# A change to a kernel

A Trainium2 kernel in raw Bass. Each change is traced through the code before it is run; then its result is given, and at the end why.

## The inputs

From the reference program:

~~~python
D_MODEL = 1024
BATCH = 1
SEQ = 256
DEPTH = 2
D_MIX = D_MODEL
POOL_WIDTH = D_MIX // 4
POOL_WINDOWS = (2, 4, 8, 16)
POOL_GROUP = POOL_WIDTH // len(POOL_WINDOWS)
QK_NOPE = 128
QK_ROPE = 64
V_HEAD = 128
ATTN_WIDTH = D_MIX - POOL_WIDTH
N_HEADS = ATTN_WIDTH // V_HEAD
Q_LORA = 384
KV_LORA = 256
IN_WIDTH = POOL_WIDTH + Q_LORA + KV_LORA + QK_ROPE
ROPE_THETA = 10000.0
Q_BLOCK = 128
N_EXPERTS = 64
TOP_K = 8
N_GROUPS = 8
TOPK_GROUPS = 4
D_EXPERT = D_MODEL // 4
ROUTED_SCALE = 2.5
DISPATCH_BLOCK = 256
DEEPNORM_ALPHA = (2.0 * DEPTH) ** 0.25
DEEPNORM_BETA = (8.0 * DEPTH) ** -0.25
LN_EPS = 1e-5
RMS_EPS = 1e-6
kernel_name = "hybrid_pool_mla_moe_deepnorm_adaln"
_drawn_inputs = setup_inputs
def setup_inputs(seed: int = 0) -> dict:
    key = jax.random.key(seed)
    ks = jax.random.split(key, 26)
    L, D, E, F = DEPTH, D_MODEL, N_EXPERTS, D_EXPERT
    def nrm(k, shape, scale):
        return jax.random.normal(k, shape, jnp.float32) * scale
    return {
        "x": nrm(ks[0], (BATCH, SEQ, D), 1.0),
        "c": nrm(ks[1], (BATCH, D), 1.0),
        "positions": (jnp.arange(SEQ, dtype=jnp.int32)[None, :]
                      + jax.random.randint(ks[2], (BATCH, 1), 0, 4096, dtype=jnp.int32)),
        "w_ada": nrm(ks[3], (L, D, 6 * D), D ** -0.5),
        "b_ada": nrm(ks[4], (L, 6 * D), 0.01),
        "w_in": nrm(ks[5], (L, D, IN_WIDTH), D ** -0.5),
        "q_norm_g": 1.0 + nrm(ks[6], (L, Q_LORA), 0.01),
        "kv_norm_g": 1.0 + nrm(ks[7], (L, KV_LORA), 0.01),
        "w_uq": nrm(ks[8], (L, Q_LORA, N_HEADS * (QK_NOPE + QK_ROPE)), Q_LORA ** -0.5),
        "w_ukv": nrm(ks[9], (L, KV_LORA, N_HEADS * (QK_NOPE + V_HEAD)), KV_LORA ** -0.5),
        "w_pool": nrm(ks[10], (L, len(POOL_WINDOWS), POOL_GROUP, POOL_GROUP), POOL_GROUP ** -0.5),
        "pool_scale": 1.0 + nrm(ks[11], (L, POOL_WIDTH), 0.1),
        "w_out": nrm(ks[12], (L, D_MIX, D), DEEPNORM_BETA * D_MIX ** -0.5),
        "ln1_g": 1.0 + nrm(ks[13], (L, D), 0.01),
        "ln1_b": nrm(ks[14], (L, D), 0.01),
        "w_router": nrm(ks[15], (L, D, E), D ** -0.5),
        "router_bias": nrm(ks[16], (L, E), 0.01),
        "w_exp_gate": nrm(ks[17], (L, E, D, F), D ** -0.5),
        "w_exp_up": nrm(ks[18], (L, E, D, F), D ** -0.5),
        "w_exp_down": nrm(ks[19], (L, E, F, D), DEEPNORM_BETA * F ** -0.5),
        "w_sh_gate": nrm(ks[20], (L, D, F), D ** -0.5),
        "w_sh_up": nrm(ks[21], (L, D, F), D ** -0.5),
        "w_sh_down": nrm(ks[22], (L, F, D), DEEPNORM_BETA * F ** -0.5),
        "ln2_g": 1.0 + nrm(ks[23], (L, D), 0.01),
        "ln2_b": nrm(ks[24], (L, D), 0.01),
    }
def setup_inputs(seed=0):
    import zlib
    import numpy as np
    out = dict(_drawn_inputs(seed))
    spreads = {}
    factors = {'q_norm_g': 7.072, 'kv_norm_g': 4.11}
    for name, (base, spread) in spreads.items():
        noise = np.random.default_rng([zlib.crc32(name.encode()), seed]).standard_normal(out[name].shape)
        drawn = base * np.exp(spread * noise) if base else spread * noise
        out[name] = __import__('jax').numpy.asarray(drawn.astype(out[name].dtype))
    for name, factor in factors.items():
        out[name] = (out[name] * factor).astype(out[name].dtype)
    return out
~~~

## The kernel

This version passes the check below. Parts that the changes do not touch are left out, as marked.

~~~python
from contextlib import ExitStack
import numpy as np
import concourse.bass as bass
from concourse import mybir
P = 128
F32 = mybir.dt.float32
F32R = mybir.dt.float32r
I32 = mybir.dt.int32
ALU = mybir.AluOpType
ACT = mybir.ActivationFunctionType
AX_X = mybir.AxisListType.X
NT = 2
T = NT * P
D = 1024
KT = D // P
L = 2
# ... lines 17 to 19 left out
QL, KVL, ROPE, NOPE, VH = 384, 256, 64, 128, 128
# ... lines 21 to 25 left out
E, NG, TOPG, TOPK = 64, 8, 4, 8
F = 256
FT = F // P
PAIR_UNIT = P // 2
QUAD_UNIT = P // 4
CYCLE = 8
CYCLES = E // CYCLE
ROUNDS = 3
RING = 4
# ... lines 35 to 39 left out
ADA_W = 2048
# ... lines 41 to 43 left out
TWO_PI_PARTS = (6.28125, 0.0019350051879882812, 3.0199159819567396e-07)
# ... lines 45 to 52 stand in the diff
C_MASK = C_ID + P
C_UP = C_MASK + 3 * P
# ... lines 55 to 57 left out
C_LT = C_FREQ + HALF
C_KEY = C_LT + NG * NG
C_KEYC = C_KEY + E
C_NUM = C_KEYC + 1
C_ORDER = C_NUM + 1
C_WEIGHT = C_ORDER + E
C_STEP = C_WEIGHT + E
C_N = C_STEP + T // QUAD_UNIT
# ... lines 66 to 90 left out
    key = (E - 1 - e) + np.where(e < RING, (RING - e) * 2.0 ** 20, 0.0)
# ... lines 92 to 100 left out
    first = band[:, :P, :].transpose(1, 0, 2).reshape(P, -1)
    second = band[:, P:, P:].transpose(1, 0, 2).reshape(P, -1)
    return c, np.ascontiguousarray(np.concatenate([first, second], axis=1).astype(np.float32))
def decoder_trunk(nc, x, c, positions, w_ada, b_ada, w_in, q_norm_g, kv_norm_g, w_uq, w_ukv, w_pool,
                  pool_scale, w_out, ln1_g, ln1_b, w_router, router_bias, w_exp_gate, w_exp_up,
                  w_exp_down, w_sh_gate, w_sh_up, w_sh_down, ln2_g, ln2_b, consts_dram, band_dram, out):
    mod_dram = nc.dram_tensor("mod_rows", (L, 6 * D), F32, kind="Internal").ap()
    ds = bass.ds
    with ExitStack() as ctx:
        ctx.enter_context(nc.allow_non_contiguous_dma(reason="short vectors laid on partitions"))
        def sb(name, cols, dt=F32, rows=P):
            return ctx.enter_context(nc.sbuf_tensor(name, [rows, cols], dt))
        def sem(name):
            return ctx.enter_context(nc.semaphore(name))
        ring = sb("ring", RING * SLOT_W)
        w1_at = -(-nc.sbuf_base // 32) * 32
        w1 = sb("w1", KT * D)
        hx = nc.alloc_sbuf_tensor_at("hx", [P, 2 * NT * D], F32R, offset=w1_at)
# ... lines 119 to 124 stand in the diff
        rows = sb("rows", 5 * D)
        temp = sb("temp", 2 * D)
        const = sb("const", C_N)
        modl = sb("modl", 2 * KT)
# ... lines 129 to 134 stand in the diff
        xT3 = xT[:, :].rearrange("p (k t) -> p k t", k=KT)
        t3 = temp[:, :].rearrange("p (j d) -> p j d", j=NT)
        g_row, lng_row, lnb_row, sc_row, sh_row = (rows[:, i * D:(i + 1) * D] for i in range(5))
        win3 = w1[:, 0:KT * INW].rearrange("p (k n) -> p k n", k=KT)
        wout3 = w1[:, :].rearrange("p (k n) -> p k n", k=KT)
        uq3 = w2[:, 0:3 * H * QW].rearrange("p (k n) -> p k n", k=3)
        ukv3 = ring[:, ADA_BUFS * ADA_W:ADA_BUFS * ADA_W + 2 * H * 256].rearrange("p (k n) -> p k n", k=2)
        router3 = router_sb[:, :].rearrange("p (k e) -> p k e", k=KT)
# ... lines 143 to 148 stand in the diff
            return ring[:, s * SLOT_W:s * SLOT_W + KT * F].rearrange("p (k f) -> p k f", k=KT)
        def up_w(s):
            return ring[:, s * SLOT_W + KT * F:s * SLOT_W + 2 * KT * F].rearrange("p (k f) -> p k f", k=KT)
        def down_w(s):
            return ring[:, s * SLOT_W + 2 * KT * F:(s + 1) * SLOT_W].rearrange("p (k d) -> p k d", k=FT)
# ... lines 154 to 184 left out
        mt = [0]
# ... lines 186 to 192 stand in the diff
        S = scat[:, T + 2 * D:].rearrange("p (j n) -> p j n", j=NT)
        hx_hi, hx_lo = (hx[:, i * NT * D:(i + 1) * NT * D].rearrange("p (j d) -> p j d", j=NT) for i in range(2))
# ... lines 195 to 197 left out
        midT = moe(FT * P).rearrange("p (k n) -> p k n", k=FT)
        R = moe(NT * E).rearrange("p (j e) -> p j e", j=NT)
# ... lines 200 to 208 stand in the diff
        Rc = moe(NT * 4).rearrange("p (j g) -> p j g", j=NT)
        gslot = moe(1)
        shmid = hTb[:, 0:4, :].rearrange("p k n -> p (k n)").rearrange("p (k t) -> p k t", k=FT)
        rbias = moe(E)
        assert mt[0] <= W2_W, mt
        shsil = temp[:, 1536:2048]
        def rt(i, n=NT * E):
            return temp[:, i:i + n]
        score = rt(0).rearrange("p (j e) -> p j e", j=NT)
# ... lines 218 to 223 left out
        G = rt(256).rearrange("p (j e) -> p j e", j=NT)
        sel = rt(640).rearrange("p (j e) -> p j e", j=NT)
# ... lines 226 to 230 left out
        kweighted = temp[0:1, 1160:1160 + E]
# ... lines 232 to 234 left out
        key = rt(1260, E)
# ... lines 236 to 241 stand in the diff
        eps_rms = small[:, 5:6]
        bn = small[:, 16:40].rearrange("p (j s) -> p j s", j=NT)
        mv = small[:, 40:44].rearrange("p (j s) -> p j s", j=NT)
        std = small[:, 44:46]
        rstd = small[:, 46:48]
# ... lines 247 to 260 left out
        ps = ctx.enter_context(nc.psum_tensor("ps", [P, 8, 512], F32))
        acc3 = ps[:, 0:4, :].rearrange("p (j h) n -> p j h n", j=NT)
        MOD_BANK = (7, 4, 7)
# ... lines 264 to 266 left out
        rope_ready layer_ready xT_done xT_ready win_in proj_done projA_ready projD_ready ssq_ready std_ready
# ... lines 268 to 274 stand in the diff
        ident_ready gates_split hi_copied hx_ready G_ready gT_done dve_link waits_passed dist_ready""".split()
# ... lines 276 to 278 left out
        gu_landed = [[sem(f"gu_landed{half}_{i}") for i in range(RING // 2)] for half in range(2)]
        down_landed = [sem(f"down_landed{i}") for i in range(RING // 2)]
        def passed(eng):
            eng.sem_inc(s["waits_passed"], 1)
        def btab_value(eng, r):
            return eng.value_load(btab[0:1, ds(r, 1)], min_val=B0, max_val=MAXB)
# ... lines 285 to 290 left out
        def start_counts(eng, counts="", twice="", ones=()):
# ... lines 292 to 298 left out
        def _(sp):
# ... lines 300 to 319 left out
            def lay(w, l):
                return w[ds(l, 1)]
# ... lines 322 to 327 left out
            def load_down(l, slots, experts):
                for slot, e in zip(slots, experts):
                    sp.dma_start(down_w(slot), w_exp_down[ds(l, 1), ds(e, 1)].rearrange("a b (k p) d -> p (a b k) d", p=P)).then_inc(down_landed[slot // 2], 16)
            def row(dst, src, sm_):
                sp.dma_start(dst, src.to_broadcast([P, D])).then_inc(sm_, 16)
            def load_w_in(l):
                src = lay(w_in, l).rearrange("a (k p) n -> p (a k) n", p=P)
# ... lines 335 to 341 stand in the diff
                ada_bias(l, 0)
# ... lines 343 to 366 left out
                sp.dma_start(wout3, lay(w_out, l).rearrange("a (k p) n -> p (a k) n", p=P)).then_inc(s["wout_in"], 16)
                sp.dma_start(router3, lay(w_router, l).rearrange("a (p k) e -> p (a k) e", k=KT)).then_inc(s["router_in"], 16)
# ... lines 369 to 371 left out
                store_mod(l, 1)
# ... lines 373 to 380 stand in the diff
                    load_gate_up(l, half, (0, 1), (0, 1))
                load_down(l, (0, 1), (0, 1))
                sp.wait_ge(s["pv_ready"], (l + 1) * H)
                sp.dma_start(gate_w(3), lay(w_sh_gate, l).rearrange("a (p k) f -> p (a k) f", k=KT)).then_inc(s["sh_landed"], 16)
                sp.dma_start(up_w(3), lay(w_sh_up, l).rearrange("a (p k) f -> p (a k) f", k=KT)).then_inc(s["sh_landed"], 16)
                sp.dma_start(down_w(3), lay(w_sh_down, l).rearrange("a (k p) d -> p (a k) d", p=P)).then_inc(s["sh_landed"], 16)
# ... lines 387 to 427 left out
        def _(pe):
            mm = nc.tensor.matmul
            tr = nc.tensor.transpose
            start_counts(pe, "gu_half_done gu_done midT_done ST_done scat_done", "gath_done gT_done down_done",
                         [s["sh_free"], *ada_used])
            pe.wait_ge(s["consts_in"], 16)
# ... lines 434 to 439 stand in the diff
                    pe.wait_ge(ada_landed[t % ADA_BUFS], (l * ADA_USES + t // ADA_BUFS + 1) * 16)
                    passed(pe)
                    for g in range(4):
# ... lines 443 to 449 stand in the diff
                    last = tr(ps[:, 6, k * P:(k + 1) * P], mod_val[0][:, k * P:(k + 1) * P], ident)
# ... lines 451 to 571 left out
                for h in range(H):
# ... lines 573 to 579 left out
                    mm(ps[:, h, P:2 * P], v[0], PT[:, h % 2, P:2 * P], start=True, stop=False)
# ... lines 581 to 638 stand in the diff
                        for part in (hx_hi, hx_lo):
                            last = mm(ps[:, B_0 + half, :], S[:, j, :], part[:, j, q],
                                      start=j == 0 and part is hx_hi, stop=j == NT - 1 and part is hx_lo)
                    last.then_inc(s["gath_done"], 1)
# ... lines 643 to 649 left out
                def turned(b):
# ... lines 651 to 669 stand in the diff
                        unit = P // len(slots)
# ... lines 671 to 675 left out
                        with pe.Fori(begin, end) as b:
# ... lines 677 to 679 left out
                            for kt in range(KT):
# ... lines 681 to 685 left out
                                for g, k in enumerate(slots):
                                    last = mm(ps[unit * g:unit * g + unit, B_F, :].rearrange("p (q f) -> p q f", q=2),
# ... lines 688 to 694 stand in the diff
                            for f in range(FT):
# ... lines 696 to 716 left out
                            for half in range(2):
                                if half == 1:
                                    pe.wait_ge(s["y1_ready"], b + 1)
                                for j in range(NT):
                                    for part in (y_hi, y_lo):
                                        last = mm(acc3[:, j, half, :], ST[:, j * P:(j + 1) * P],
                                                  part[:, half * 512:(half + 1) * 512], start=False, stop=True,
                                                  skip_group_check=True)
                            last.then_inc(s["scat_done"], 1)
                last = btab_value(pe, CYCLES * ROUNDS)
                pe.wait_ge(s["hT_ready"], (last + l + 1) * 2)
# ... lines 728 to 740 stand in the diff
                    fn(xT3[:, kt, :], ps[:, 4 + kt // 2, (kt % 2) * T:(kt % 2 + 1) * T], ACT.Identity,
                       scale=modl[:, KT + kt:KT + kt + 1], bias=modl[:, kt:kt + 1]).then_inc(s["xT_ready"], 1)
                act.wait_ge(s["proj_done"], l + 1)
                fn(proj3[:, 0, :].rearrange("p (b n) -> p b n", b=2), ps[:, 0:2, 0:HW], ACT.Copy).then_inc(s["projA_ready"], 1)
# ... lines 745 to 783 left out
                for h in range(H):
# ... lines 785 to 789 left out
                    fn(PT[:, h % 2, :], ps[:, h, 0:3 * P], ACT.Copy).then_inc(s["PT_ready"], 1)
# ... lines 791 to 814 stand in the diff
                    fn(G_sb[:, half * 512:(half + 1) * 512], ps[:, B_0 + half, :], ACT.Copy).then_inc(s["G_ready"], 1)
                def gathered_T(b, half):
# ... lines 817 to 829 stand in the diff
                        act.wait_ge(s["gu_done"], b + 1)
                        act.wait_ge(s["mid_ready"], b)
                        fn(sil, ps[:, B_F, 0:F], ACT.Silu).then_inc(s["sil_ready"], 1)
                        for half in range(2):
# ... lines 834 to 840 stand in the diff
            start_counts(pool, "S_ready rc_ready dist_ready")
            eng.memset(eps_ln, LN_EPS)
# ... lines 843 to 849 stand in the diff
                    eng.tensor_tensor(S.rearrange("p j (g n) -> p j g n", g=n), iota,
                                      Rc[:, :, 0:n].unsqueeze(3).to_broadcast(shape), ALU.subtract).then_inc(s["dist_ready"], 1)
# ... lines 852 to 870 stand in the diff
                    end = btab_value(pool, i * ROUNDS)
                    for rd in range(ROUNDS):
                        begin, end = end, btab_value(pool, i * ROUNDS + rd + 1)
                        copies = l * (CYCLES * ROUNDS) + i * ROUNDS + rd
                        experts = [placed(pool, i * CYCLE + 2 * rd + g) for g in range(2 if rd < 2 else 4)]
# ... lines 876 to 884 left out
                        last.then_inc(s["rc_ready"], 1)
# ... lines 886 to 897 stand in the diff
            links = [0, 0]
# ... lines 899 to 904 left out
            v.tensor_copy(btab[0:1, CYCLES * ROUNDS:CYCLES * ROUNDS + 1], ubase).then_inc(s["table_ready"], 1)
# ... lines 906 to 924 left out
            dve.wait_ge(s["rope_ready"], 1)
# ... lines 926 to 936 stand in the diff
                    if part == 1:
                        dve.wait_ge(s["mod1_summed"], l + 1)
                    else:
                        dve.wait_ge(ada_used[(part * KT + KT - 1) % ADA_BUFS], l * ADA_USES + (part * KT + KT - 1) // ADA_BUFS + 2)
                    dve.wait_ge(s["bias_in"], (l * 3 + part + 1) * 64)
# ... lines 942 to 1021 left out
                def norm_stats(which, j):
                    for half in range(2):
                        q = slice(half * 512, (half + 1) * 512)
                        if which == 0:
                            dve.wait_ge(s["mix_done"], (l * NT + j) * 2 + half + 1)
                        link(v.tensor_tensor(t3[:, j, q], acc3[:, j, half, :], g_row[:, q], ALU.mult))
                        link(v.scalar_tensor_tensor(t3[:, j, q], x3[:, j, q], ALPHA, t3[:, j, q], ALU.mult, ALU.add))
                        ins = v.bn_stats(bn[:, j, 6 * half:6 * half + 6], t3[:, j, q])
                    link(ins, own=True)
                    v.bn_aggr(mv[:, j, :], bn[:, j, :]).then_inc(s["ln_stats"], 1)
# ... lines 1032 to 1054 stand in the diff
                link(v.tensor_scalar(score, score, 1.0, None, ALU.add))
# ... lines 1056 to 1083 left out
                for j in range(NT):
                    ins = v.match_replace(sel[:, j, :], top8[:, j, :], masked[:, j, :], -3e38)
# ... lines 1086 to 1114 stand in the diff
                link(v.tensor_reduce(kcnt, kabove, AX_X, ALU.add))
# ... lines 1116 to 1120 left out
                link(v.tensor_tensor_scan(kcum, ones[0:1, 0:CYCLES * ROUNDS], kmax, ubase, ALU.mult, ALU.add))
# ... lines 1122 to 1133 stand in the diff
                    for g in range(4):
                        q = slice(g * QUAD_UNIT, (g + 1) * QUAD_UNIT)
                        parts_of_gate = ps[q, B_T, P:P + 16].rearrange("p (s g) -> p g s", g=4)
                        v.tensor_reduce(gslot[q, :], parts_of_gate[:, g, :], AX_X, ALU.add)
                    return v.tensor_copy(ST.rearrange("p (j n) -> p j n", j=NT),
                                         ps[:, B_T, 0:2 * (P + 16)].rearrange("p (j n) -> p j n", j=NT)[:, :, 0:P])
# ... lines 1140 to 1146 left out
                with dve.Fori(0, CYCLES * ROUNDS) as r:
                    begin, end = blocks(dve, r)
                    with dve.Fori(begin, end) as b:
# ... lines 1150 to 1160 left out
                        turned(b + 1).then_inc(s["ST_ready"], 1)
                total = btab_value(dve, CYCLES * ROUNDS)
                dve.wait_ge(s["scat_done"], total)
                dve.wait_ge(s["hT_ready"], (total + l + 1) * 2)
                dve.wait_ge(s["rows2_in"], (l + 1) * 48)
# ... lines 1166 to 1175 stand in the diff
def kernel(**inputs):
# ... lines 1177 to 1189 left out
~~~

## The check

Each version is built for the chip and then run in the instruction-level simulator with its race detector on. The run must end, and the outputs must be finite and agree with the reference within bounds. A version can fail by a data race, a semaphore race, a deadlock, NaN or inf, wrong values, a read of memory that it has not written, or a refusal by the build. The simulator fills memory that was never written with NaN and refuses most reads of bytes that still belong to an earlier tile. The race detector takes semaphore waits and drains, with what follows from them, as order. Queue order serves between TensorE's matmuls and transposes, except in the row-tile case below; on another engine it does not order a compute instruction's write after an earlier compute instruction's read, whatever the distance. It also counts as data races, when nothing orders them, two engines on one PSUM bank and 32-partition quadrant, reads included; two matmuls from different row tiles of one tiling mode into one bank and quadrant; and two Pool instructions in which different Q7 cores both read or both write the same 16 partitions, the cores being counted from each operand's start partition. A wait on an engine's compute instruction covers its earlier compute instructions. Most reads of SBUF or PSUM bytes last written under another tensor's name are refused, padding included.

## Change 1, to the kernel above

~~~diff
--- before.py
+++ after.py
@@ -45,8 +45,7 @@
 MAGIC = 12582912.0
 SLOT_W = 3 * KT * F
 WIN_FIRST = 3
-DVE_LINKS = 93
-W2_W = 4448
+W2_W = 3456
 B0 = 1
 MAXB = B0 + L * CYCLES * (2 * (T // PAIR_UNIT) + T // QUAD_UNIT)
 C_ID = 0
@@ -119,6 +118,7 @@
         w2_at = -(-nc.sbuf_base // 32) * 32
         w2 = sb("w2", W2_W)
         scat = ctx.enter_context(nc.sbuf_tensor("scat", [P, T + 2 * D + NT * P], F32R))
+        idg = ctx.enter_context(nc.sbuf_tensor("idg", [P, 8 + P + 8], F32R))
         router_sb = sb("router_sb", KT * E)
         x_sb = sb("x_sb", NT * D)
         xT = sb("xT", KT * T)
@@ -129,6 +129,7 @@
         c32 = sb("c32", KT * 32)
         small = sb("small", 112)
         colv = sb("colv", 8)
+        colm = sb("colm", 6 * KT)
         btab = sb("btab", CYCLES * ROUNDS + 1, I32, 1)
         otab = sb("otab", E, I32, 1)
         x3 = x_sb[:, :].rearrange("p (j d) -> p j d", j=NT)
@@ -143,6 +144,7 @@
         ident = const[:, C_ID:C_ID + P]
         mask = const[:, C_MASK:C_MASK + 3 * P]
         upper = const[:, C_UP:C_UP + P]
+        steady = const[:, C_MASK:C_MASK + 4 * P]
         ones = const[:, C_ONE:C_ONE + P]
         freq = const[:, C_FREQ:C_FREQ + HALF]
         def gate_w(s):
@@ -186,7 +188,6 @@
         def moe(n):
             mt[0] += n
             return w2[:, mt[0] - n:mt[0]]
-        h2p = moe(NT * D).rearrange("p (j d) -> p j d", j=NT)
         hTb = moe(KT * P).rearrange("p (k n) -> p k n", k=KT)
         ST = scat[:, 0:T]
         y_hi, y_lo = scat[:, T:T + D], scat[:, T + D:T + 2 * D]
@@ -200,9 +201,6 @@
         ghl_at = w2_at + 4 * mt[0]
         moe(2 * NT * E)
         G2 = nc.alloc_sbuf_tensor_at("G2", [P, 2 * NT * E], F32R, offset=ghl_at)[:, :].rearrange("p (s j e) -> p s j e", s=2, j=NT)
-        idg_at = w2_at + 4 * mt[0]
-        moe(8 + P + 8)
-        idg = nc.alloc_sbuf_tensor_at("idg", [P, 8 + P + 8], F32R, offset=idg_at)
         TW = 8 + P
         turn_by = (idg[:, 8:8 + TW], idg[:, 0:TW])
         slot_gates = [idg[:, a:a + 8].rearrange("p (s g) -> p s g", s=2) for a in (8 + P, 0)]
@@ -236,6 +234,8 @@
         above = rt(1324, E)
         place = rt(1388, E)
         ecol = rt(1452, 3)
+        g1_col, b1_col, sc2_col, sh2_col, gain_col, offset_col = (colm[:, i * KT:(i + 1) * KT] for i in range(6))
+        warm = small[:, 109:110]
         posi = small[:, 0:2].bitcast(I32)
         posf = small[:, 2:4]
         eps_ln = small[:, 4:5]
@@ -268,7 +268,7 @@
         lat_ready krp_ready band_in tm_done tm_ready lat_done latT_ready krT_done krT_ready vec_in wpool_in pool_done
         pool_ready w2_in jobs_done jobsA_ready jobsD_ready qr_ready qrT_done qrT_ready scores_done s_ready
         exp_ready probs_ready pT_done PT_ready pv_done pv_ready wout_in mix_done rows1_in rows2_in ln_stats
-        ln_std folded fold_link x1_ready x2_ready win_rest_in h2_ready h2T_done h2T_ready router_in rbias_in logits_done esc_ready sh_up_done
+        ln_std cols_in t_ready h2A_ready h2D_ready first_link gates_ready table_warm back_done lo_ready order_read x1_ready x2_ready win_rest_in h2T_done router_in rbias_in logits_done esc_ready sh_up_done R_ready
         shsil_ready shmid_ready sel_ready sh_gate_done rank_done table_ready rg_ready
         sh_landed gu_half_done S_ready gath_done hT_ready gu_done sil_ready mid_ready midT_done midT_ready down_done
         ST_done ST_ready y0_ready y1_ready scat_done sh_free out_done ang_ready hi_ready y_free count_ready key_ready place_ready order_done gc_ready rc_ready pro_link
@@ -335,7 +335,7 @@
                 sp.dma_start(win3[:, 0:WIN_FIRST, :], src[:, 0:WIN_FIRST, :]).then_inc(s["win_in"], 16)
                 sp.dma_start(win3[:, WIN_FIRST:KT, :], src[:, WIN_FIRST:KT, :]).then_inc(s["win_rest_in"], 16)
             sp.wait_ge(s["table_ready"], 1)
-            with sp.Fori(0, L) as l:
+            for l in range(L):
                 def mod_row(dst, m, sm_):
                     row(dst, mod_dram[ds(l, 1), m * D:(m + 1) * D], sm_)
                 sp.wait_ge(s["sh_free"], l + 1)
@@ -373,8 +373,9 @@
                 mod_row(g_row, 2, s["rows1_in"])
                 ada_tiles(l, 20, 24)
                 store_mod(l, 2)
-                mod_row(sc_row, 4, s["rows1_in"])
-                mod_row(sh_row, 3, s["rows1_in"])
+                for dst, src in ((g1_col, lay(ln1_g, l)), (b1_col, lay(ln1_b, l)),
+                                 (sc2_col, mod_dram[ds(l, 1), 4 * D:5 * D]), (sh2_col, mod_dram[ds(l, 1), 3 * D:4 * D])):
+                    sp.dma_start(dst, src.rearrange("a (p k) -> p (a k)", k=KT)).then_inc(s["cols_in"], 16)
                 sp.wait_ge(s["jobs_done"], (l + 1) * 12)
                 sp.dma_start(rbias, lay(router_bias, l).to_broadcast([P, E])).then_inc(s["rbias_in"], 16)
                 for half in range(2):
@@ -434,6 +435,9 @@
             pe.wait_ge(s["c_in"], 16)
             tr(ps[:, 4, 0:KT], c8, ident[0:KT, 0:KT]).then_inc(s["cT_done"], 1)
             pe.wait_ge(s["c32_ready"], 1)
+            def keep_busy(bank, n, width=512):
+                for _ in range(n):
+                    mm(ps[:, bank, 0:width], ident, steady[:, 0:width], start=True, stop=True)
             def modulation(l, part, kts=range(KT)):
                 for kt in kts:
                     t = part * KT + kt
@@ -443,7 +447,7 @@
                         last = mm(ps[32 * g:32 * g + 32, MOD_BANK[part], :], c32v[:, kt, :], ada[t % ADA_BUFS][:, g, :],
                                   start=kt == 0, stop=kt == KT - 1)
                     last.then_inc(ada_used[t % ADA_BUFS], 1)
-            with pe.Fori(0, L) as l:
+            for l in range(L):
                 modulation(l, 0)
                 pe.wait_ge(s["mod_val_ready"], l * 3 + 1)
                 for k in range(4):
@@ -581,58 +585,63 @@
                     mm(ps[:, h, P:2 * P], v[1], PT[:, h % 2, 2 * P:3 * P], start=False, stop=True).then_inc(s["pv_done"], 1)
                 pe.wait_ge(s["wout_in"], (l + 1) * 16)
                 pe.wait_ge(s["pv_ready"], (l + 1) * H)
-                for j in range(NT):
-                    for half in range(2):
-                        for kt in range(KT):
-                            last = mm(acc3[:, j, half, :], xT3[:, kt, j * P:(j + 1) * P],
-                                      wout3[:, kt, half * 512:(half + 1) * 512], start=kt == 0, stop=kt == KT - 1)
-                        last.then_inc(s["mix_done"], 1)
+                def mix(j, half):
+                    for kt in range(KT):
+                        last = mm(acc3[:, j, half, :], xT3[:, kt, j * P:(j + 1) * P],
+                                  wout3[:, kt, half * 512:(half + 1) * 512], start=kt == 0, stop=kt == KT - 1)
+                    last.then_inc(s["mix_done"], 1)
+                def turn_normed(j):
+                    pe.wait_ge(s["t_ready"], l * NT + j + 1)
+                    tv = t3[:, j, :].rearrange("p (q k) -> p k q", k=KT)
+                    for kt in range(KT):
+                        tr(ps[:, 4 + kt // 2, (kt % 2) * T + j * P:(kt % 2) * T + (j + 1) * P],
+                           tv[:, kt, :], ident).then_inc(s["h2T_done"], 1)
+                mix(0, 0)
+                mix(0, 1)
                 pe.wait_ge(s["mod_val_ready"], l * 3 + 3)
-                for j in range(NT):
-                    for kt in range(KT):
-                        if kt % 4 == 0:
-                            pe.wait_ge(s["h2_ready"], (l * NT + j) * 2 + kt // 4 + 1)
-                        last = tr(ps[:, 4 + kt // 2, (kt % 2) * T + j * P:(kt % 2) * T + (j + 1) * P],
-                                  h2p[:, j, kt * P:(kt + 1) * P], ident)
-                        if kt % 2 and j == NT - 1:
-                            last.then_inc(s["h2T_done"], 1)
-                pe.wait_ge(s["h2T_ready"], (l + 1) * 4)
-                pe.wait_ge(s["router_in"], (l + 1) * 16)
-                for j in range(NT):
-                    for kt in range(KT):
-                        last = mm(ps[:, 4, j * E:(j + 1) * E], xT3[:, kt, j * P:(j + 1) * P], router3[:, kt, :],
-                                  start=kt == 0, stop=kt == KT - 1)
-                last.then_inc(s["logits_done"], 1)
-                pe.wait_ge(s["sh_landed"], (l + 1) * 48)
-                def shared(w, bank, f):
-                    for kt in range(KT):
+                mix(1, 0)
+                turn_normed(0)
+                mix(1, 1)
+                keep_busy(0, 4)
+                turn_normed(1)
+                def shared(w, bank, f, kts=range(KT)):
+                    for kt in kts:
                         last = mm(ps[:, bank, f * T:(f + 1) * T], w[:, kt, f * P:(f + 1) * P], xT3[:, kt, :],
                                   start=kt == 0, stop=kt == KT - 1)
                     return last
-                shared(gate_w(3), 5, 0)
-                shared(gate_w(3), 5, 1).then_inc(s["sh_gate_done"], 1)
+                pe.wait_ge(s["h2A_ready"], (l + 1) * KT)
+                pe.wait_ge(s["router_in"], (l + 1) * 16)
+                pe.wait_ge(s["sh_landed"], (l + 1) * 48)
+                for kt in range(KT):
+                    pe.wait_ge(s["h2D_ready"], l * KT + kt + 1)
+                    for j in range(NT):
+                        last = mm(ps[:, j, 0:E], xT3[:, kt, j * P:(j + 1) * P], router3[:, kt, :],
+                                  start=kt == 0, stop=kt == KT - 1)
+                    if kt == KT - 1:
+                        last.then_inc(s["logits_done"], 1)
+                    shared(gate_w(3), 2, 0, (kt,))
+                shared(gate_w(3), 2, 1).then_inc(s["sh_gate_done"], 1)
+                shared(up_w(3), 3, 0)
+                for j in range(NT):
+                    for half in range(2):
+                        for k in range(4):
+                            last = tr(ps[:, 4 + 2 * j + half, k * P:(k + 1) * P],
+                                      xT3[:, 4 * half + k, j * P:(j + 1) * P], ident)
+                        last.then_inc(s["back_done"], 1)
                 pe.wait_ge(s["sel_ready"], l + 1)
-                mm(ps[:, 7, 0:E], upper, sel[:, 0, :], start=True, stop=True)
-                mm(ps[:, 7, E:2 * E], ones, sel[:, 0, :], start=True, stop=False)
-                mm(ps[:, 7, E:2 * E], upper, sel[:, 1, :], start=False, stop=True)
-                for j in range(NT):
-                    mm(ps[0:E, 7, 2 * E:3 * E], ones[:, 0:E], sel[:, j, :], start=j == 0, stop=j == 1)
-                for j in range(NT):
-                    last = mm(ps[0:E, 7, 3 * E:3 * E + 1], sel[:, j, :], ones[:, 0:1], start=j == 0, stop=j == 1)
+                mm(ps[:, 0, 0:E], upper, sel[:, 0, :], start=True, stop=True)
+                mm(ps[:, 0, E:2 * E], ones, sel[:, 0, :], start=True, stop=False)
+                mm(ps[:, 0, E:2 * E], upper, sel[:, 1, :], start=False, stop=True)
+                for j in range(NT):
+                    mm(ps[0:E, 0, 2 * E:3 * E], ones[:, 0:E], sel[:, j, :], start=j == 0, stop=j == 1)
+                for j in range(NT):
+                    last = mm(ps[0:E, 0, 3 * E:3 * E + 1], sel[:, j, :], ones[:, 0:1], start=j == 0, stop=j == 1)
                 last.then_inc(s["rank_done"], 1)
-                shared(up_w(3), 6, 0)
+                shared(up_w(3), 3, 1).then_inc(s["sh_up_done"], 1)
                 pe.wait_ge(s["place_ready"], l + 1)
                 passed(pe)
-                mm(ps[0:1, 7, 4 * E:5 * E], ecol[0:E, 2:3], place[0:E, :], start=True, stop=True)
-                mm(ps[0:1, 7, 5 * E:6 * E], const[0:E, C_NUM:C_NUM + 1], place[0:E, :], start=True, stop=True).then_inc(s["order_done"], 1)
-                shared(up_w(3), 6, 1).then_inc(s["sh_up_done"], 1)
-                pe.wait_ge(s["shmid_ready"], l + 1)
-                for f in range(FT):
-                    for j in range(NT):
-                        for half in range(2):
-                            last = mm(acc3[:, j, half, :], shmid[:, f, j * P:(j + 1) * P],
-                                      down_w(3)[:, f, half * 512:(half + 1) * 512], start=f == 0, stop=f == FT - 1)
-                last.then_inc(s["sh_free"], 1)
+                mm(ps[0:1, 0, 4 * E:5 * E], ecol[0:E, 2:3], place[0:E, :], start=True, stop=True)
+                mm(ps[0:1, 0, 5 * E:6 * E], const[0:E, C_NUM:C_NUM + 1], place[0:E, :], start=True, stop=True).then_inc(s["order_done"], 1)
                 def gather(half):
                     q = slice(half * 512, (half + 1) * 512)
                     for j in range(NT):
@@ -651,19 +660,33 @@
                     for j in range(NT):
                         last = mm(ps[:, B_T, j * TW:(j + 1) * TW], S[:, j, :], turn_by[j], start=True, stop=True)
                     last.then_inc(s["ST_done"], 1)
-                pe.wait_ge(s["table_ready"], l + 2)
+                b0 = B0 if l == 0 else btab_value(pe, CYCLES * ROUNDS)
+                pe.wait_ge(s["S_ready"], b0 + 2 * l + 1)
+                pe.wait_ge(s["hx_ready"], (l + 1) * 4)
+                passed(pe)
+                gather(0)
+                gather(1)
+                pe.wait_ge(s["gates_ready"], l + 1)
+                passed(pe)
+                turned(b0)
                 pe.wait_ge(s["shmid_ready"], l + 1)
                 passed(pe)
-                b0 = pe.value_load(btab[0:1, 0:1], min_val=B0, max_val=MAXB)
-                pe.wait_ge(s["S_ready"], b0 + l + 1)
-                pe.wait_ge(s["hx_ready"], (l + 1) * NT)
-                gather(0)
-                gather(1)
-                turned(b0)
+                for j in reversed(range(NT)):
+                    if j == 0:
+                        pe.wait_ge(s["order_read"], l + 1)
+                        passed(pe)
+                    for f in range(FT):
+                        for half in range(2):
+                            last = mm(acc3[:, j, half, :], shmid[:, f, j * P:(j + 1) * P],
+                                      down_w(3)[:, f, half * 512:(half + 1) * 512], start=f == 0, stop=f == FT - 1)
+                last.then_inc(s["sh_free"], 1)
                 pe.wait_ge(s["G_ready"], (b0 + l + 1) * 2)
+                passed(pe)
                 turn_gathered(b0, 0)
                 turn_gathered(b0, 1)
-                with pe.Fori(0, CYCLES) as i:
+                pe.wait_ge(s["table_ready"], l + 2)
+                passed(pe)
+                for i in range(CYCLES):
                     end = btab_value(pe, i * ROUNDS)
                     for rd, slots in enumerate(((0, 1), (2, 3), (0, 1, 2, 3))):
                         begin, end = end, btab_value(pe, i * ROUNDS + rd + 1)
@@ -688,7 +711,7 @@
                                               hTb[:, kt, unit * g:unit * g + unit], gate_up(k)[:, :, kt, :],
                                               start=kt == 0, stop=kt == KT - 1)
                             last.then_inc(s["gu_done"], 1)
-                            pe.wait_ge(s["S_ready"], b + l + 2)
+                            pe.wait_ge(s["S_ready"], b + 2 * l + 3)
                             gather(0)
                             pe.wait_ge(s["mid_ready"], b + 1)
                             pe.wait_ge(s["ST_ready"], b + l + 1)
@@ -728,13 +751,18 @@
         @block.scalar
         def _(act):
             fn = nc.scalar.activation
+            tables = [0]
+            def table_for(function):
+                act.wait_ge(s["table_warm"], tables[0])
+                fn(warm, eps_ln, function).then_inc(s["table_warm"], 1)
+                tables[0] += 1
             start_counts(act, "sil_ready", "hT_ready G_ready")
             act.wait_ge(s["cT_done"], 1)
             fn(c32v, ps[:, 4, 0:KT].unsqueeze(2).to_broadcast([P, KT, 32]), ACT.Silu).then_inc(s["c32_ready"], 1)
             act.wait_ge(s["ang_ready"], 1)
             fn(sinv, ang, ACT.Sin)
             fn(cosv, red, ACT.Sin).then_inc(s["rope_ready"], 1)
-            with act.Fori(0, L) as l:
+            for l in range(L):
                 act.wait_ge(s["modl_ready"], l + 1)
                 for kt in range(KT):
                     act.wait_ge(s["xT_done"], l * (KT // 2) + kt // 2 + 1)
@@ -791,24 +819,28 @@
                     if h >= 1:
                         mixed(h - 1)
                 mixed(H - 1)
-                def norm(which):
-                    for j in range(NT):
-                        count = (2 * l + which) * NT + j + 1
-                        act.wait_ge(s["ln_stats"], count)
-                        fn(std[:, j:j + 1], mv[:, j, 1:2], ACT.Sqrt, bias=eps_ln).then_inc(s["ln_std"], 1)
-                norm(0)
-                for b in range(4):
-                    act.wait_ge(s["h2T_done"], l * 4 + b + 1)
-                    fn(xT3[:, 2 * b:2 * b + 2, :], ps[:, 4 + b, :].rearrange("p (k t) -> p k t", k=2), ACT.Copy).then_inc(s["h2T_ready"], 1)
+                def norm(which, j):
+                    table_for(ACT.Sqrt)
+                    act.wait_ge(s["ln_stats"], (2 * l + which) * NT + j + 1)
+                    fn(std[:, j:j + 1], mv[:, j, 1:2], ACT.Sqrt, bias=eps_ln).then_inc(s["ln_std"], 1)
+                norm(0, 0)
+                act.wait_ge(s["mix_done"], l * 4 + 2)
+                for kt in range(KT):
+                    act.wait_ge(s["h2T_done"], l * NT * KT + (kt | 1) + 1)
+                    fn(xT3[:, kt, 0:P], ps[:, 4 + kt // 2, (kt % 2) * T:(kt % 2) * T + P], ACT.Identity,
+                       scale=gain_col[:, kt:kt + 1], bias=offset_col[:, kt:kt + 1]).then_inc(s["h2A_ready"], 1)
+                norm(0, 1)
+                table_for(ACT.Exp)
                 act.wait_ge(s["x1_ready"], l + 1)
                 act.wait_ge(s["logits_done"], l + 1)
-                fn(score.rearrange("p j e -> p (j e)"), ps[:, 4, 0:NT * E], ACT.Exp, scale=-1.0).then_inc(s["esc_ready"], 1)
-                act.wait_ge(s["mix_done"], (l + 1) * NT * 2)
-                act.wait_ge(s["h2_ready"], (l + 1) * NT * 2)
-                for j in range(NT):
-                    fn(hx_hi[:, j, :], h2p[:, j, :], ACT.Copy).then_inc(s["hi_copied"], 1)
+                fn(score, ps[:, 0:2, 0:E], ACT.Exp, scale=-1.0).then_inc(s["esc_ready"], 1)
+                table_for(ACT.Silu)
                 act.wait_ge(s["sh_gate_done"], l + 1)
-                fn(shsil, ps[:, 5, :], ACT.Silu).then_inc(s["shsil_ready"], 1)
+                fn(shsil, ps[:, 2, :], ACT.Silu).then_inc(s["shsil_ready"], 1)
+                for n in range(4):
+                    j, half = divmod(n, 2)
+                    act.wait_ge(s["back_done"], l * 4 + n + 1)
+                    fn(hx_hi[:, j, half * 512:(half + 1) * 512], ps[:, 4 + n, :], ACT.Copy).then_inc(s["hi_copied"], 1)
                 def gathered(b, half):
                     act.wait_ge(s["gath_done"], (b + l) * 2 + half + 1)
                     passed(act)
@@ -817,13 +849,13 @@
                     act.wait_ge(s["gT_done"], (b + l) * 2 + half + 1)
                     passed(act)
                     fn(hTb[:, 4 * half:4 * half + 4, :], ps[:, B_1 - half, :].rearrange("p (k n) -> p k n", k=4), ACT.Copy).then_inc(s["hT_ready"], 1)
-                act.wait_ge(s["table_ready"], l + 2)
-                passed(act)
-                b0 = act.value_load(btab[0:1, 0:1], min_val=B0, max_val=MAXB)
+                b0 = B0 if l == 0 else btab_value(act, CYCLES * ROUNDS)
                 for half in range(2):
                     gathered(b0, half)
                 for half in range(2):
                     gathered_T(b0, half)
+                act.wait_ge(s["table_ready"], l + 2)
+                passed(act)
                 with act.Fori(0, CYCLES * ROUNDS) as r:
                     begin, end = blocks(act, r)
                     with act.Fori(begin, end) as b:
@@ -834,7 +866,8 @@
                             gathered(b + 1, half)
                         for half in range(2):
                             gathered_T(b + 1, half)
-                norm(1)
+                for j in range(NT):
+                    norm(1, j)
         @block.gpsimd
         def _(pool):
             eng = nc.gpsimd
@@ -843,7 +876,7 @@
             eng.memset(eps_rms, RMS_EPS).then_inc(s["eps_set"], 1)
             pool.wait_ge(s["consts_in"], 16)
             eng.tensor_copy(idg[:, 8:8 + P], ident).then_inc(s["ident_ready"], 1)
-            with pool.Fori(0, L) as l:
+            for l in range(L):
                 def one_hot(count, n):
                     shape = [P, NT, n, P // n]
                     iota = const[:, C_IOTA:C_IOTA + P // n].unsqueeze(1).unsqueeze(1).to_broadcast(shape)
@@ -852,19 +885,21 @@
                     pool.wait_ge(s["dist_ready"], count)
                     passed(pool)
                     return eng.tensor_scalar(S, S, 0.0, None, ALU.is_equal)
-                product = hTb.rearrange("p k n -> p (k n)")
-                pool.wait_ge(s["rows1_in"], (l + 1) * 80)
-                pool.wait_ge(s["jobs_done"], (l + 1) * 12)
+                first = B0 if l == 0 else btab_value(pool, CYCLES * ROUNDS)
+                pool.wait_ge(s["R_ready"], l + 1)
                 passed(pool)
-                eng.tensor_tensor(product, lnb_row, sc_row, ALU.mult).then_inc(s["fold_link"], 1)
-                pool.wait_ge(s["fold_link"], l + 1)
+                eng.tensor_copy(Rc[:, :, 0:2], R[:, :, 0:2]).then_inc(s["first_link"], 1)
+                pool.wait_ge(s["first_link"], l + 1)
                 passed(pool)
-                eng.tensor_tensor(sh_row, sh_row, product, ALU.add)
-                eng.tensor_tensor(sc_row, sc_row, lng_row, ALU.mult).then_inc(s["folded"], 1)
-                for j in range(NT):
-                    pool.wait_ge(s["hi_copied"], l * NT + j + 1)
-                    passed(pool)
-                    eng.tensor_tensor(hx_lo[:, j, :], h2p[:, j, :], hx_hi[:, j, :].bitcast(F32), ALU.subtract).then_inc(s["hx_ready"], 1)
+                one_hot(first + 2 * l + 1, 2).then_inc(s["S_ready"], 1)
+                pool.wait_ge(s["gates_split"], 2 * l + 2)
+                passed(pool)
+                for g in range(2):
+                    for j in range(NT):
+                        last = eng.tensor_copy(slot_gates[j][:, :, 2 * g:2 * g + 2], G2[:, :, j, g:g + 1].to_broadcast([P, 2, 2]))
+                last.then_inc(s["gates_ready"], 1)
+                pool.wait_ge(s["ST_done"], first + l + 1)
+                passed(pool)
                 pool.wait_ge(s["table_ready"], l + 2)
                 passed(pool)
                 with pool.Fori(0, CYCLES) as i:
@@ -886,12 +921,12 @@
                         with pool.Fori(begin, end) as b:
                             pool.wait_ge(s["rc_ready"], copies + 1 + b)
                             pool.wait_ge(s["ST_done"], b + l)
-                            one_hot(b + l + 1, len(experts)).then_inc(s["S_ready"], 1)
+                            one_hot(b + 2 * l + 2, len(experts)).then_inc(s["S_ready"], 1)
                             eng.tensor_scalar(Rc[:, :, 0:len(experts)], Rc[:, :, 0:len(experts)], -float(width * QUAD_UNIT), None, ALU.add).then_inc(s["rc_ready"], 1)
                 last = btab_value(pool, CYCLES * ROUNDS)
                 pool.wait_ge(s["rc_ready"], (l + 1) * (CYCLES * ROUNDS) + last)
                 pool.wait_ge(s["ST_done"], last + l)
-                one_hot(last + l + 1, 4).then_inc(s["S_ready"], 1)
+                one_hot(last + 2 * l + 2, 4).then_inc(s["S_ready"], 1)
         @block.vector
         def _(dve):
             v = nc.vector
@@ -926,11 +961,11 @@
             dve.wait_ge(s["eps_set"], 1)
             dve.wait_ge(s["c32_ready"], 1)
             dve.wait_ge(s["x_in"], 16)
-            with dve.Fori(0, L) as l:
+            for l in range(L):
                 def link(ins, own=False):
                     links[1] += 1
                     ins.then_inc(s["dve_link"], 1)
-                    dve.wait_ge(s["dve_link"], l * DVE_LINKS + links[1])
+                    dve.wait_ge(s["dve_link"], links[1])
                     if own:
                         passed(dve)
                 def mod_value(part, plus_one):
@@ -1032,23 +1067,27 @@
                 def normalise(which, j):
                     dve.wait_ge(s["ln_std"], (2 * l + which) * NT + j + 1)
                     link(v.reciprocal(rstd[:, j:j + 1], std[:, j:j + 1]))
-                    link(v.tensor_scalar(t3[:, j, :], t3[:, j, :], mv[:, j, 0:1], rstd[:, j:j + 1], ALU.subtract, ALU.mult))
+                    return v.tensor_scalar(t3[:, j, :], t3[:, j, :], mv[:, j, 0:1], rstd[:, j:j + 1], ALU.subtract, ALU.mult)
                 def norm_x(j):
                     link(v.tensor_tensor(x3[:, j, :], t3[:, j, :], lng_row, ALU.mult))
                     return v.tensor_tensor(x3[:, j, :], x3[:, j, :], lnb_row, ALU.add)
                 mod_value(2, slice(0, 64)).then_inc(s["mod_val_ready"], 1)
-                dve.wait_ge(s["rows1_in"], (l + 1) * 80)
-                for j in range(NT):
-                    norm_stats(0, j)
-                    normalise(0, j)
-                    dve.wait_ge(s["folded"], l + 1)
-                    nv, gain, offset = (r.rearrange("p (q k) -> p q k", k=KT) for r in (t3[:, j, :], sc_row, sh_row))
-                    for part in range(2):
-                        ks = slice(part * KT // 2, (part + 1) * KT // 2)
-                        hv = h2p[:, j, :].rearrange("p (k q) -> p q k", k=KT)[:, :, ks]
-                        link(v.tensor_tensor(hv, nv[:, :, ks], gain[:, :, ks], ALU.mult))
-                        v.tensor_tensor(hv, hv, offset[:, :, ks], ALU.add).then_inc(s["h2_ready"], 1)
+                dve.wait_ge(s["cols_in"], (l + 1) * 64)
+                v.tensor_tensor(gain_col, g1_col, sc2_col, ALU.mult)
+                link(v.tensor_tensor(offset_col, b1_col, sc2_col, ALU.mult))
+                link(v.tensor_tensor(offset_col, offset_col, sh2_col, ALU.add))
+                dve.wait_ge(s["rows1_in"], (l + 1) * 48)
+                norm_stats(0, 0)
+                normalise(0, 0).then_inc(s["t_ready"], 1)
+                dve.wait_ge(s["t_ready"], l * NT + 1)
                 norm_x(0)
+                norm_stats(0, 1)
+                normalise(0, 1).then_inc(s["t_ready"], 1)
+                dve.wait_ge(s["mix_done"], (l + 1) * 4)
+                for kt in range(KT):
+                    dve.wait_ge(s["h2T_done"], (l * NT + 1) * KT + (kt | 1) + 1)
+                    v.tensor_scalar(xT3[:, kt, P:T], ps[:, 4 + kt // 2, (kt % 2) * T + P:(kt % 2 + 1) * T],
+                                    gain_col[:, kt:kt + 1], offset_col[:, kt:kt + 1], ALU.mult, ALU.add).then_inc(s["h2D_ready"], 1)
                 norm_x(1).then_inc(s["x1_ready"], 1)
                 dve.wait_ge(s["esc_ready"], l + 1)
                 dve.wait_ge(s["rbias_in"], (l + 1) * 16)
@@ -1086,29 +1125,38 @@
                 link(ins)
                 v.tensor_tensor(sel, sel, masked, ALU.not_equal).then_inc(s["sel_ready"], 1)
                 dve.wait_ge(s["sel_ready"], l + 1)
+                dve.wait_ge(s["rank_done"], l + 1)
+                rk = ps[:, 0, 0:NT * E].rearrange("p (j e) -> p j e", j=NT)
+                link(v.scalar_tensor_tensor(R, rk, 1024.0, sel, ALU.add, ALU.mult))
+                v.tensor_scalar(R, R, -1024.0, None, ALU.add).then_inc(s["R_ready"], 1)
+                v.tensor_copy(ecol[0:E, 2:3], ps[0:E, 0, 3 * E:3 * E + 1])
+                v.scalar_tensor_tensor(ecol[0:E, 0:1], ps[0:E, 0, 3 * E:3 * E + 1], float(E), const[0:E, C_KEYC:C_KEYC + 1], ALU.mult, ALU.add)
+                link(v.scalar_tensor_tensor(key[0:E, :], ps[0:E, 0, 2 * E:3 * E], float(E), const[0:E, C_KEY:C_KEY + E], ALU.mult, ALU.add))
+                link(v.tensor_scalar(above[0:E, :], key[0:E, :], ecol[0:E, 0:1], None, ALU.is_gt))
+                link(v.tensor_reduce(ecol[0:E, 1:2], above[0:E, :], AX_X, ALU.add))
+                v.tensor_scalar(place[0:E, :], const[0:E, C_ORDER:C_ORDER + E], ecol[0:E, 1:2], None, ALU.is_equal).then_inc(s["place_ready"], 1)
+                for n in range(4):
+                    j, half = divmod(n, 2)
+                    q = slice(half * 512, (half + 1) * 512)
+                    dve.wait_ge(s["hi_copied"], l * 4 + n + 1)
+                    v.tensor_tensor(hx_lo[:, j, q], ps[:, 4 + n, :], hx_hi[:, j, q].bitcast(F32), ALU.subtract).then_inc(s["hx_ready"], 1)
                 link(v.tensor_tensor(G, sel, score, ALU.mult))
                 link(v.tensor_reduce(gsum, G, AX_X, ALU.add))
                 link(v.reciprocal(grec, gsum))
                 for j in range(NT):
                     ins = v.tensor_scalar(G[:, j, :], G[:, j, :], grec[:, j:j + 1], ROUTED, ALU.mult, ALU.mult)
                 link(ins)
-                dve.wait_ge(s["rank_done"], l + 1)
-                rk = ps[:, 7, 0:NT * E].rearrange("p (j e) -> p j e", j=NT)
-                v.scalar_tensor_tensor(R, rk, 1024.0, sel, ALU.add, ALU.mult)
-                v.tensor_copy(ecol[0:E, 2:3], ps[0:E, 7, 3 * E:3 * E + 1])
-                v.scalar_tensor_tensor(ecol[0:E, 0:1], ps[0:E, 7, 3 * E:3 * E + 1], float(E), const[0:E, C_KEYC:C_KEYC + 1], ALU.mult, ALU.add)
-                link(v.scalar_tensor_tensor(key[0:E, :], ps[0:E, 7, 2 * E:3 * E], float(E), const[0:E, C_KEY:C_KEY + E], ALU.mult, ALU.add))
-                link(v.tensor_scalar(above[0:E, :], key[0:E, :], ecol[0:E, 0:1], None, ALU.is_gt))
-                link(v.tensor_reduce(ecol[0:E, 1:2], above[0:E, :], AX_X, ALU.add))
-                v.tensor_scalar(place[0:E, :], const[0:E, C_ORDER:C_ORDER + E], ecol[0:E, 1:2], None, ALU.is_equal).then_inc(s["place_ready"], 1)
-                v.tensor_scalar(R, R, -1024.0, None, ALU.add)
                 v.tensor_copy(G2[:, 0], G).then_inc(s["gates_split"], 1)
-                dve.wait_ge(s["gates_split"], l + 1)
-                v.tensor_tensor(G2[:, 1], G, G2[:, 0].bitcast(F32), ALU.subtract)
+                dve.wait_ge(s["gates_split"], 2 * l + 1)
+                v.tensor_tensor(G2[:, 1], G, G2[:, 0].bitcast(F32), ALU.subtract).then_inc(s["gates_split"], 1)
+                dve.wait_ge(s["shsil_ready"], l + 1)
+                dve.wait_ge(s["sh_up_done"], l + 1)
+                v.tensor_tensor(shmid.rearrange("p k t -> p (k t)"), shsil, ps[:, 3, :], ALU.mult).then_inc(s["shmid_ready"], 1)
                 dve.wait_ge(s["order_done"], l + 1)
-                cnt = ps[0:1, 7, 4 * E:5 * E]
-                v.tensor_copy(otab[0:1, :], ps[0:1, 7, 5 * E:6 * E])
-                link(v.tensor_tensor(kweighted, cnt, const[0:1, C_WEIGHT:C_WEIGHT + E], ALU.mult))
+                cnt = ps[0:1, 0, 4 * E:5 * E]
+                v.tensor_copy(otab[0:1, :], ps[0:1, 0, 5 * E:6 * E])
+                v.tensor_tensor(kweighted, cnt, const[0:1, C_WEIGHT:C_WEIGHT + E], ALU.mult).then_inc(s["order_read"], 1)
+                dve.wait_ge(s["order_read"], l + 1)
                 steps = T // QUAD_UNIT
                 link(v.tensor_tensor(kabove, kweighted.unsqueeze(2).to_broadcast([1, E, steps]),
                                      const[0:1, C_STEP:C_STEP + steps].unsqueeze(1).to_broadcast([1, E, steps]), ALU.is_gt))
@@ -1122,12 +1170,9 @@
                 v.tensor_copy(btab[0:1, 1:CYCLES * ROUNDS + 1], kcum)
                 link(v.tensor_copy(btab[0:1, 0:1], ubase))
                 v.tensor_copy(ubase, kcum[:, CYCLES * ROUNDS - 1:CYCLES * ROUNDS]).then_inc(s["table_ready"], 1)
-                dve.wait_ge(s["shsil_ready"], l + 1)
-                dve.wait_ge(s["sh_up_done"], l + 1)
-                v.tensor_tensor(shmid.rearrange("p k t -> p (k t)"), shsil, ps[:, 6, :], ALU.mult).then_inc(s["shmid_ready"], 1)
                 dve.wait_ge(s["table_ready"], l + 2)
                 passed(dve)
-                b0 = dve.value_load(btab[0:1, 0:1], min_val=B0, max_val=MAXB)
+                b0 = btab_value(dve, 0)
                 def turned(b):
                     dve.wait_ge(s["ST_done"], b + l + 1)
                     passed(dve)
@@ -1166,10 +1211,9 @@
                 for j in range(NT):
                     norm_stats(1, j)
                 for j in range(NT):
-                    normalise(1, j)
+                    link(normalise(1, j))
                     norm_x(j).then_inc(s["x2_ready"], 1)
                 dve.wait_ge(s["x2_ready"], (l + 1) * NT)
-            assert links[1] == DVE_LINKS, links
 _INS = ["x", "c", "positions", "w_ada", "b_ada", "w_in", "q_norm_g", "kv_norm_g", "w_uq", "w_ukv", "w_pool",
         "pool_scale", "w_out", "ln1_g", "ln1_b", "w_router", "router_bias", "w_exp_gate", "w_exp_up",
         "w_exp_down", "w_sh_gate", "w_sh_up", "w_sh_down", "ln2_g", "ln2_b"]
~~~

### Trace

1. The hunks, in order.
 - Constants: `DVE_LINKS` goes and `W2_W` drops from 4448 to 3456.
 - Tensors: `idg` and `colm` are new; `steady` is a view of `const`; `h2p` goes; `idg` leaves w2; `warm` is one column of `small`.
 - Semaphores: `cols_in`, `t_ready`, `h2A_ready`, `h2D_ready`, `first_link`, `gates_ready`, `table_warm`, `back_done`, `order_read` and `R_ready` are new (so is `lo_ready`, with no printed use).
 - SP: the layer loop is unrolled and four column DMAs replace two row DMAs.
 - PE: `mix` is interleaved with `turn_normed`, logits go to banks 0 and 1, the shared gate to 2, the shared up to 3, back transposes to 4 to 7, rank and order to bank 0; `b0` is loaded earlier.
 - ACT: `table_for`, ACT evacuation of token half 0, per-bank hi copies, early `b0`.
 - Pool: the fold goes; an early one-hot and early gates come in.
 - DVE: column gain and offset, half 1 of xT, `hx_lo`, reordered routing.

2. Space and views. `uq3` needs 3 × 6 × 192 = 3456 columns (6 heads, 128 + 64 wide), exactly `W2_W`. The moe block loses 2048 + 144 of at most 4448 and keeps at most 2256. `steady` spans C_MASK to C_MASK + 512, which is the mask plus `upper`, both inside `const`. `mt[0] <= W2_W` holds.

3. Layout. `tv` takes d = 8q + k, and `src.rearrange("a (p k) -> p (a k)")` puts d = 8p + k at partition p, column k. Router and shared gate and up weights use `(p k)` too. The back transpose puts k = 4·half + n at column block n of bank 4 + 2j + half, which is the k-major layout `h2p` had. The values agree.

4. Does `turn_normed(1)` write banks 4 to 7 while ACT reads token half 0 there? Its wait is `t_ready` 2 in layer 0. That comes from `normalise(0, 1)`, which waits `ln_std` 2, which ACT issues in `norm(0, 1)` after its eight reads. A wait on a compute instruction covers the engine's earlier compute instructions, so this closes. ACT waits `(kt | 1) + 1`, so both transposes of a bank are done before it is read; DVE does the same with 8 more.

5. xT overwrites. ACT writes tokens 0 to 127 after `mix_done` 2, when both j=0 groups have read them; `mix(1, ·)` reads tokens 128 to 255. DVE writes those after `mix_done` 4. `keep_busy(0, 4)` overwrites bank 0 after `turn_normed(0)` waited `t_ready`, which follows the linked reads of banks 0 and 1. These close.

6. Columns. `cols_in` counts 4 × 16 = 64 per layer and `rows1_in` 3 × 16 = 48. `gain_col` is written before a linked instruction, and ACT reaches it through `h2T_done`, which follows `t_ready`. `warm` is written by ACT with its own count, and `eps_ln` was set before DVE let ACT into the layer. Closed.

7. Banks 0 to 7 in routing. ACT reads logits in banks 0 and 1, and PE rewrites bank 0 after `sel_ready`, behind `esc_ready`. Bank 2 is read for `shsil` and bank 3 for `shmid`; down projections for j=1 wait `shmid_ready`, those for j=0 wait `order_read`. Each back transpose bank is copied by ACT, then read by DVE after `hi_copied` n + 1. Gathers wait `hx_ready` 4. No two engines meet in one bank here.

8. Block counts, taking `S_ready` to start at 1 with B0. The early one-hot raises it to 2 and PE waits b0 + 1 = 2. The loop's one-hot for b=1 waits `dist_ready` 3 and gives 3, that for b=2 gives 4, and PE at b=1 waits b + 3 = 4. At the end of layer 0 it is last + 2; PE's last trip b = last − 1 waits last + 2. Layer 1's early one uses last + 3. The repeated S for the first block is written after `ST_done` first + l + 1, so PE has finished with S. Gates: expert 0 fills columns 0 and 1, expert 1 columns 2 and 3, fitting two 64-row units, and the printed key puts low experts first. Closed.

9. The early `b0`. In layer 1, PE runs `b0 = B0 if l == 0 else btab_value(pe, CYCLES * ROUNDS)`, a load of btab[24]. The old code loaded btab[0] after `table_ready` l + 2. Now the load stands just after the matmul carrying `order_done`, with no table wait. Value wanted: layer 0's total, which DVE keeps in `ubase`. Who next writes btab[24]? DVE in layer 1: `v.tensor_copy(btab[0:1, 1:CYCLES * ROUNDS + 1], kcum)`, covering elements 1 to 24.

10. Is that write held until PE has loaded? From `sel_ready` on, the printed DVE waits before it are `sel_ready`, `rank_done`, `hi_copied`, `gates_split`, `shsil_ready`, `sh_up_done`, `order_done`, `order_read` and links. `order_read` and the links are DVE's own. `order_done` and `sh_up_done` are PE increments on matmuls placed before the load. The first PE increments after the load are `gath_done` and `ST_done`, and DVE waits `ST_done` only in `turned`, after the table. `passed(pe)` raises `waits_passed`, for which no printed line waits. Nothing orders the load before the write.

11. Could the left-out lines between `kabove` and the scan hold the order? They are unchanged context. In the old order `shmid_ready` came after the table, so a wait there for gathers or `sh_free` of the same layer could not have been met. An unchanged wait at that place cannot name a PE event after the new load.

12. ACT does the same: its last increment before `b0` is `hi_copied` 8 in layer 1, DVE waits exactly that for `hx_lo`, and the load follows. Pool loads `first` at the head of layer 1 and then waits `R_ready`; its previous increment DVE depends on is the last one-hot of layer 0. Its next ones, among them `first_link`, `S_ready` and `gates_ready`, do not feed `order_done`. So three engines read btab[24] unordered with DVE's write. The Trainium skill's overview says that engines run in parallel and synchronise only through semaphores. If the write came first, layer 1 would start from its end total, and the counts would no longer be met. The several DVE instructions after `order_done` make the load likely to win, so the value may well be right in the run.

13. Layer 0 uses the constant B0, so the exposure begins at l = 1. The remaining risk is whether the detector follows register loads of SBUF; they are accesses to SBUF memory. Forecast: the build and layer 0 go through, then an unordered read and write of btab's last element is reported in layer 1. A hang from a late load ranks below it, since it needs an unlucky schedule.

Verdict before the run: it fails with a data race (chance of passing: 27 in 100).

### Result

The version failed with a data race.

~~~text
RaceCondition: Single-core race (core 0)
WRITE(btab) without proper synchronization with prior op READ(btab) which is PE_sequencer instruction #3145, but this WRITE is only synchronized with PE_sequencer instructions through #3144.
Prior Instruction I-5105 :  PE TensorLoad out=[R[PE_tmp_load_btab_5104]] in=[dt.int32@btab_set+24:[[25, 1], [1, 1]]] 
Current Instruction I-10393 : DVE TensorCopy wait:S[dve_link]>=161 out=[dt.int32@btab_set+1:[[25, 1], [1, 24]]] in=[dt.float32@temp_set+1112:[[2048, 1], [1, 24]]] 
~~~

## Trying a fix

Steps 9 to 12 found this fault: PE's load I-5105 (#3145) of btab[24] against DVE's `kcum` copy I-10393, ordered only through #3144. ACT's and Pool's loads share it. Each load must precede an increment that reaches DVE before that copy; Pool already holds the value in `last`.

~~~diff
--- before.py
+++ after.py
@@ -639,4 +639,5 @@
                 last.then_inc(s["rank_done"], 1)
                 shared(up_w(3), 3, 1).then_inc(s["sh_up_done"], 1)
+                b0 = B0 if l == 0 else btab_value(pe, CYCLES * ROUNDS)
                 pe.wait_ge(s["place_ready"], l + 1)
                 passed(pe)
@@ -661,5 +662,4 @@
                         last = mm(ps[:, B_T, j * TW:(j + 1) * TW], S[:, j, :], turn_by[j], start=True, stop=True)
                     last.then_inc(s["ST_done"], 1)
-                b0 = B0 if l == 0 else btab_value(pe, CYCLES * ROUNDS)
                 pe.wait_ge(s["S_ready"], b0 + 2 * l + 1)
                 pe.wait_ge(s["hx_ready"], (l + 1) * 4)
@@ -838,4 +838,5 @@
                 act.wait_ge(s["sh_gate_done"], l + 1)
                 fn(shsil, ps[:, 2, :], ACT.Silu).then_inc(s["shsil_ready"], 1)
+                b0 = B0 if l == 0 else btab_value(act, CYCLES * ROUNDS)
                 for n in range(4):
                     j, half = divmod(n, 2)
@@ -850,5 +851,4 @@
                     passed(act)
                     fn(hTb[:, 4 * half:4 * half + 4, :], ps[:, B_1 - half, :].rearrange("p (k n) -> p k n", k=4), ACT.Copy).then_inc(s["hT_ready"], 1)
-                b0 = B0 if l == 0 else btab_value(act, CYCLES * ROUNDS)
                 for half in range(2):
                     gathered(b0, half)
@@ -886,5 +886,5 @@
                     passed(pool)
                     return eng.tensor_scalar(S, S, 0.0, None, ALU.is_equal)
-                first = B0 if l == 0 else btab_value(pool, CYCLES * ROUNDS)
+                first = B0 if l == 0 else last
                 pool.wait_ge(s["R_ready"], l + 1)
                 passed(pool)
~~~

PE's load now precedes the matmul carrying `order_done`, and ACT's precedes the copies carrying `hi_copied`; DVE waits for both before the `kcum` copy. Pool's `last` is loaded before its final one-hot of layer 0, whose `S_ready` PE's last trip awaits. Counts and space stay the same. The risks are Pool's register living across the unrolled layer boundary and a second fault in layer 1 behind this one; neither shows in the printed code. Chance of passing: 73 in 100.

The patched version passed the check.

The run confirms the order for all three loads together; no run tested the PE, ACT and Pool hunks one by one, and the patched version was not run on a chip. The patch cures the fault: PE and ACT load earlier, and Pool reuses a value it already holds. It adds no wait and keeps the early start of the first block. The Pool register did live across the unrolled layer boundary. The printed code shows no other place to mend.

## Why change 1 failed

The rule comes from the check: DVE's write to `btab` needs every other engine's earlier read of the bytes it overwrites ordered before it by semaphore waits or drains, directly or through other engines. Before the change, the load stood behind `table_ready` l + 2, and PE's later increments carried it to DVE before the next layer's write.

A load that lost the race would read layer 1's end total as its start. A hang on a chip is possible but not shown; not run.

The trace in hindsight. The forecast was right. Steps 9 and 10 decided it, and they hold. Step 11 argued about left-out lines between `kabove` and the scan from the old order; the message bears it out for PE. The result also settles step 13's doubt: the detector does follow register loads of SBUF. Step 12 found the same exposure on ACT and Pool. The message names only PE, and the patched version orders all three, so no run shows the other two as faults alone. The wrong start counts named in step 12 did not come up in a run.

To carry over. When a register load of a table in SBUF is moved ahead of the wait for that table's update, name the next writer and find, for each loading engine, an order from the load to the write: usually an increment issued after the load that the writer waits for before it writes, directly or through other engines, as Pool's load reaches DVE through PE.
